# A change to a kernel

A Trainium2 kernel in raw Bass. Each change is traced through the code before it is run; then its result is given, and at the end why.

## The inputs

From the reference program:

~~~python
D_MODEL = 1024
BATCH = 1
SEQ = 512
DEPTH = 2
MIX_WIDTH = D_MODEL
PLE_DIM = 256
QBLOCK = 128
EPS = 1e-6
W_A = MIX_WIDTH // 4
POOL_WINDOWS = (2, 4, 8, 16)
N_POOL_GROUPS = 4
POOL_GC = W_A // N_POOL_GROUPS
W_B = MIX_WIDTH - W_A
DV_B = 128
H_B = W_B // DV_B
DK_B = DV_B // 2
B_ROT = DK_B // 4
ROPE_THETA = 500000.0
W_C = MIX_WIDTH // 2
DV_C = 128
H_C = W_C // DV_C
D_NOPE = 128
D_ROPE = 64
DQK_C = D_NOPE + D_ROPE
Q_LORA = 256
KV_LORA = 128
MLA_THETA = 10000.0
W_D = MIX_WIDTH - W_C
DK_D = 128
DV_D = 128
H_D = W_D // DV_D
CONV_K = 4
CHUNK = 64
CONV_CH = H_D * (2 * DK_D + DV_D)
EVEN_WIDTHS = (W_A, W_A, 2 * H_B * DK_B, 2 * H_B * DK_B, H_B * DV_B, W_B)
ODD_WIDTHS = (Q_LORA, KV_LORA, D_ROPE, W_C, CONV_CH, H_D, H_D, W_D)
N_MIXERS = 2
N_META = 16
BLOCK = 128
NEG_INF = -1e30
FOX_HEADS = 16
FOX_HEAD_DIM = D_MODEL // FOX_HEADS
FOX_IN = 3 * D_MODEL + FOX_HEADS
FOX_FORGET_BIAS = 2.0
HG_HEADS = 8
HG_KEY_DIM = 128
HG_VAL_DIM = D_MODEL // HG_HEADS
TOP_K = 2
def setup_inputs(seed=0):
    out = dict(first_inputs(seed))
    for name, value in second_inputs(seed + 1).items():
        if name != "x":
            out[name + "_2"] = value
    return out
def setup_inputs(seed=0):
    import zlib
    import numpy as np
    out = dict(_drawn_inputs(seed))
    spreads = {}
    factors = {'ev_pool_scale': 7.374,
     'ev_q_norm': 5.483,
     'ev_k_norm': 5.06,
     'ev_subln': 4.211,
     'od_q_a_norm': 8.0,
     'od_kv_a_norm': 8.0,
     'od_q_norm': 8.0,
     'od_k_norm': 8.0,
     'od_a_log': 2.766,
     'od_o_norm': 7.001,
     'meta_tokens_2': 3.446,
     'fox_norm_2': 6.846,
     'fox_b_f_2': 4.09,
     'fox_q_norm_2': 6.543,
     'fox_k_norm_2': 8.0,
     'hg_norm_2': 5.93,
     'hg_b_f_2': 29.049,
     'hg_lb_logits_2': 4.099,
     'hg_o_norm_2': 8.0,
     'moe_norm_2': 3.715,
     'moe_b_grp_2': 8.0,
     'moe_b_rt_2': 5.928}
    for name, (base, spread) in spreads.items():
        noise = np.random.default_rng([zlib.crc32(name.encode()), seed]).standard_normal(out[name].shape)
        drawn = base * np.exp(spread * noise) if base else spread * noise
        out[name] = jnp.asarray(drawn.astype(out[name].dtype))
    for name, factor in factors.items():
        out[name] = (out[name] * factor).astype(out[name].dtype)
    return out
~~~

## The kernel

This version passes the check below. Parts that the changes do not touch are left out, as marked.

~~~python
import math
import concourse.bass as bass
import numpy as np
from concourse import mybir
from contextlib import ExitStack
F32 = mybir.dt.float32
I32 = mybir.dt.int32
ALU = mybir.AluOpType
ACT = mybir.ActivationFunctionType
AX = mybir.AxisListType
P = 128
D = 1024
KD = D // P
SEQ, META = 512, 16
TOKENS = SEQ + META
EPS = 1e-6
TILES = [(0, META)] + [(META + P * i, P) for i in range(SEQ // P)]
NT = [(P * i, P) for i in range(4)] + [(SEQ, TOKENS - SEQ)]
XT = [1, 2, 3, 4]
ALLT = [0, 1, 2, 3, 4]
# ... lines 21 to 24 left out
DQK = DNOPE + DROPE
HD = 4
FH, FD = 16, 64
HG = 8
NEXP, GROUPS, EPG, DFF = 32, 4, 8, 512
ROWS = 64
OVER = 16
SLOTS = (NEXP + OVER) * ROWS
def host_constants():
    i = np.arange(P)
    c = {}
    c["identity"] = np.eye(P)
    c["power"] = np.full((P, 1), -0.5)
    c["causal"] = np.where(i[None, :] <= i[:, None], 0.0, NEG)
    c["future"] = np.where(i[None, :] <= i[:, None], 0.0, -NEG)
    c["tail_future"] = np.where((i[:, None] % 32 < 16) & (i[None, 0:16] > i[:, None] % 32), -NEG, 0.0)
    c["upto"] = (i[:, None] <= i[None, :])
    c["before"] = (i[:, None] < i[None, :])
    j = np.arange(32)
    pairs = lambda b: (j[:, None] // (2 * b) == j[None, :] // (2 * b)) & (j[:, None] // b % 2 == 0) & (j[None, :] // b % 2 == 1)
    c["masks"] = np.tile(np.concatenate([pairs(1 << n) for n in range(5)] + [np.eye(32)], 1), (4, 1))
    c["later"] = np.where(i[None, :] >= i[:, None], 0.0, NEG)
# ... lines 47 to 52 stand in the diff
    start = np.ones(TOKENS); start[[a for a, _ in TILES]] = 0
    c["carry"] = np.tile(start, (P, 1))
    t = np.arange(SEQ)
    c["pool"] = np.concatenate([np.repeat((1.0 / np.minimum(t + 1, w))[None], 64, 0) for w in (2, 4)] + [np.repeat((1.0 / np.minimum(t + 1, w))[None], 64, 0) for w in (8, 16)], 0).reshape(2, P, SEQ).transpose(1, 0, 2).reshape(P, 2 * SEQ)
    at, out = {}, []
    n = 0
    for k, v in c.items():
        at[k] = (n, v.shape[1])
        n += v.shape[1]
        out.append(v.astype(np.float32))
    return at, np.ascontiguousarray(np.concatenate(out, 1))
# ... lines 64 to 66 left out
    def up(self, step=1):
        self.count += step
        return self.sem, step
    def at(self, n):
        return self.sem, self.base + n
    def last(self):
        return self.at(self.count)
class Program:
    def __init__(self, nc, ctx, a, const_at):
        self.nc, self.ctx, self.a, self.const_at = nc, ctx, a, const_at
        self.signals = {}
        sb = lambda name, shape, dt=F32: ctx.enter_context(nc.sbuf_tensor(name, shape, dt))
        self.ring = sb("weight_ring", [P, 4, 4096])
        self.hT = sb("hidden_T", [P, KD, TOKENS])
        self.h = sb("hidden", [P, 5, D])
# ... lines 82 to 88 stand in the diff
        self.stop = 0
        self.chunks, self.slots, self.turns, self.earlier = [], [], [], []
        self.fed = 0
        self.ring_in = [self.sem(f"weights_in_{n}") for n in range(4)]
        self.used = {}
        self.gate_rows = nc.dram_tensor("forget_gate_rows", (FH, TOKENS), F32).ap()
        self.over_sems, self.gather_sems, self.gathers = [], [], 0
    def sem(self, name):
        return self.ctx.enter_context(self.nc.semaphore(name))
    def sig(self, *names):
        out = []
        for n in names:
            if n not in self.signals:
                self.signals[n] = Signal(self.sem(n))
            s = self.signals[n]
            s.base += s.count
            s.count = 0
            out.append(s)
        return out if len(out) > 1 else out[0]
    def c(self, name):
        a, w = self.const_at[name]
        return self.const[:, a:a + w]
    def gain(self, n):
        return self.gains[:, n * KD:(n + 1) * KD]
    def take(self, *shape):
        n = int(np.prod(shape))
        ap = self.arena[:, self.top:self.top + n]
        self.top += n
        assert self.top <= self.arena_cols, (self.top, self.arena_cols)
        if len(shape) == 2:
            ap = ap.rearrange("p (a b) -> p a b", a=shape[0])
        if len(shape) == 3:
            ap = ap.rearrange("p (a b c) -> p a b c", a=shape[0], b=shape[1])
        return ap
    def plan(self, src, kchunks, width, slot=None):
        n = len(self.chunks)
        slot = n % 4 if slot is None else slot
        earlier = [i for i in range(n) if self.slots[i] == slot]
        self.chunks.append((src, kchunks, width))
# ... lines 128 to 138 left out
    def feed(self, sp, upto):
        upto = min(upto, len(self.chunks))
        while self.fed < upto:
            n = self.fed
            src, k, w = self.chunks[n]
            if self.earlier[n] is not None:
                sp.wait_ge(*self.used[self.earlier[n]])
            sp.dma_start(self.weights(n), src.rearrange("(k p) w -> p k w", p=P)).then_inc(self.ring_in[self.slots[n]], 16)
# ... lines 147 to 149 left out
def stage_load(g):
    nc, a = g.nc, g.a
    loaded, angled, sined, chain, zeroed = g.sig("inputs_loaded", "angles_ready", "sines_ready", "vector_step", "padding_zeroed")
# ... lines 153 to 158 left out
    with nc.Block() as block:
# ... lines 160 to 174 left out
        def _(dve):
# ... lines 176 to 183 left out
            c2 = float(np.float32(TWO_PI - c1))
# ... lines 185 to 206 left out
def zero_expert_rows(g, sp):
# ... lines 208 to 211 left out
    rows = g.a["y_rows"][NEXP * ROWS:].rearrange("(p n) (two c) -> p (n two) c", p=P, c=512)
    sp.dma_start(rows, zeros.to_broadcast([P, OVER * ROWS // P * 2, 512])).then_inc(*g.x_rows_zeroed.up(16))
def inverse_root(g, pool, out, sums, scale, chain, done, times=None):
    g.nc.gpsimd.tensor_scalar(out, sums, scale, EPS, ALU.mult, ALU.add).then_inc(*chain.up())
# ... lines 216 to 223 left out
def stage_norm(g, tiles, gain, ring_upto, keep=None, ahead=None):
# ... lines 225 to 227 left out
    squared, rooted, scaled, transposed, moved, chain = g.sig("rows_squared", "norm_ready", "rows_scaled", "rows_transposed", "transposed_moved", "gpsimd_step")
    sq = g.take(2, D)
    rows = keep if keep is not None else g.take(2, D)
    nrows = 5 if keep is not None else 2
    ss, rs = g.take(5), g.take(5)
    normed = gain is not None
    with nc.Block() as block:
# ... lines 235 to 240 left out
        def _(act):
            if normed:
                def square(i):
                    t = tiles[i]
                    n = TILES[t][1]
                    if i >= 2:
                        act.wait_ge(*squared.last())
                    nc.scalar.activation(sq[0:n, 0, :], g.h[0:n, t, :], ACT.Square, accum_out=ss[0:n, i:i + 1]).then_inc(*squared.up())
                square(0)
                for i, t in enumerate(tiles):
# ... lines 251 to 257 left out
                    nc.scalar.activation(rows[0:n, i % nrows, :], g.h[0:n, t, :], ACT.Copy, scale=rs[0:n, i:i + 1]).then_inc(*scaled.up())
        @block.vector
        def _(dve):
            if normed:
                for i in range(1, len(tiles), 2):
# ... lines 263 to 265 left out
                    nc.vector.tensor_tensor_reduce(out=sq[r, 1, :], in0=g.h[r, tiles[i], :], in1=g.h[r, tiles[i], :], scale=1.0, scalar=0.0,
                                                   op0=ALU.mult, op1=ALU.add, accum_out=ss[r, i:i + 1]).then_inc(*squared_v.up())
            for i, t in enumerate(tiles):
                a, n = TILES[t]
                for half in range(2):
                    dve.wait_ge(*transposed.at(i + 1))
                    src = g.psum[:, 2 * (i % 2) + half, :].rearrange("p (c n) -> p c n", c=4)[:, :, 0:n]
                    dst = g.hT[:, 4 * half:4 * half + 4, a:a + n]
                    if normed:
                        nc.vector.tensor_tensor(dst, src, gain[:, 4 * half:4 * half + 4].unsqueeze(2).to_broadcast([P, 4, n]), ALU.mult).then_inc(*moved.up())
                    else:
                        nc.vector.tensor_copy(dst, src).then_inc(*moved.up())
        @block.gpsimd
        def _(pool):
            if normed:
                for i, t in enumerate(tiles):
                    n = TILES[t][1]
                    pool.wait_ge(*(squared_v if i % 2 else squared).at(i // 2 + 1))
                    inverse_root(g, pool, rs[0:n, i:i + 1], ss[0:n, i:i + 1], 1.0 / D, chain, rooted)
        @block.tensor
        def _(pe):
            for i, t in enumerate(tiles):
# ... lines 288 to 292 left out
                for c in range(KD):
                    src = rows[0:n, i % nrows, c * P:(c + 1) * P] if normed else g.h[0:n, t, c * P:(c + 1) * P]
                    last = nc.tensor.transpose(g.psum[:, 2 * (i % 2) + c // 4, (c % 4) * P:(c % 4) * P + n], src, g.c("identity")[0:n, 0:n])
                last.then_inc(*transposed.up())
    g.top = mark
def products(nc, out, left, right):
    for i, (l, r) in enumerate(zip(left, right)):
        last = nc.tensor.matmul(out, l, r, start=i == 0, stop=i == len(left) - 1)
    return last
def rows_by_weights(g, pe, out, t, chunk, kchunks=KD, src=None):
    a, n = TILES[t]
    src = g.hT if src is None else src
# ... lines 305 to 311 left out
def stage_out(g, tiles, chunks, ring_upto, src=None):
    nc = g.nc
    mark = g.top
    ready, added, padded, parted, gathered = g.sig("product_ready", "residual_added", "padding_zeroed", "parts_placed", "parts_ready")
    if 0 in tiles:
        few, part = g.take(KD, 32), g.take(2, P)
# ... lines 318 to 322 left out
    with nc.Block() as block:
        @block.tensor
        def _(pe):
            u = 0
            for n, (kind, half, t) in enumerate(units):
# ... lines 328 to 337 left out
                if kind == "whole":
                    rows_by_weights(g, pe, g.psum[:, u % 4, :], t, chunks[half], src=src).then_inc(*ready.up())
                else:
                    pe.wait_ge(*parted.at(half + 1))
                    for j in range(4):
                        last = nc.tensor.matmul(g.psum[0:META, u % 4, j * P:(j + 1) * P], g.c("identity")[:, 32 * j:32 * j + META], part[:, half, :], start=True, stop=True)
                    last.then_inc(*ready.up())
# ... lines 345 to 351 left out
        def _(pool):
            if 0 in tiles:
                nc.gpsimd.memset(few[:, :, META:], 0.0).then_inc(*padded.up())
                nc.gpsimd.tensor_copy(few[:, :, 0:META], g.hT[:, :, 0:META]).then_inc(*padded.up())
        @block.scalar
        def _(act):
            if 0 in tiles:
                for half in range(2):
                    act.wait_ge(*gathered.at(half + 1))
                    nc.scalar.activation(part[:, half, :], g.psum[:, 4, 0:P], ACT.Copy).then_inc(*parted.up())
        @block.vector
        def _(dve):
            u = 0
            for kind, half, t in units:
# ... lines 366 to 368 left out
                dve.wait_ge(*ready.at(u + 1))
# ... lines 370 to 373 left out
def stage_ple(g, layer, chunks, proj_chunk, ring_upto):
    nc = g.nc
    mark = g.top
    p_in, ready, gated, multiplied, added, proj_ready = g.sig("ple_input_loaded", "product_ready", "gate_ready", "gate_applied", "residual_added", "ple_product_ready")
# ... lines 378 to 380 left out
    with nc.Block() as block:
        @block.tensor
        def _(pe):
# ... lines 384 to 386 left out
            for half, chunk in enumerate(chunks):
                g.weights_wait(pe, chunk)
                for t in XT:
# ... lines 390 to 392 left out
                    rows_by_weights(g, pe, g.psum[:, u % 2, :], t, chunk).then_inc(*ready.up())
# ... lines 394 to 396 left out
                    products(nc, g.psum[:, 2 + u % 2, :], [pT[:, k, a - META:a - META + n] for k in range(2)], [w[:, k, 512 * half:512 * half + 512] for k in range(2)]).then_inc(*proj_ready.up())
# ... lines 398 to 405 left out
        def _(act):
            for u in range(8):
                act.wait_ge(*ready.at(u + 1))
# ... lines 409 to 427 left out
def stage_even_in(g, chunks, ring_upto):
    nc = g.nc
    ready, freed_a, freed_v, squared, summed, normed, rotated, transposed, placed, chain, gchain, gains_in, rooted = g.sig(
# ... lines 431 to 443 left out
    sq, qn = g.take(2, 384), g.take(2, 384)
    ss = g.take(2, 6)
# ... lines 446 to 468 left out
                    last = nc.tensor.transpose(g.psum[:, 6 + i % 2, j * P:(j + 1) * P], qn[:, i % 2, j * P:(j + 1) * P], g.c("identity"))
# ... lines 470 to 599 left out
class Pooling:
    def __init__(self, g):
        self.g = g
        self.loaded, self.zeroed, self.pooled, self.mixed, self.chain, self.done = g.sig(
            "pool_weights_loaded", "padding_zeroed", "pooled", "pool_product_ready", "gpsimd_step", "pool_gated")
        self.wp = g.take(2, P)
        self.scale = g.take(2)
# ... lines 607 to 619 left out
    def windows(self, pool):
        g, nc, s, chain, pooled = self.g, self.g.nc, self.s, self.chain, self.pooled
# ... lines 622 to 626 left out
        for n in range(2):
            src, dst = g.e_in[:, n, :], s[:, n, 0, :]
# ... lines 629 to 637 left out
            halves = [(0, 0), (64, 1)] if n == 0 else [(0, 0), (64, 1)]
# ... lines 639 to 644 left out
    def products(self, pe):
        pe.wait_ge(*self.loaded.at(96))
        for n in range(2):
            pe.wait_ge(*self.pooled.at(n + 1))
            products(self.g.nc, self.g.psum[:, 5 + 2 * n, :], [self.wp[:, n, :]], [self.s[:, n, 0, 16:]]).then_inc(*self.mixed.up())
# ... lines 650 to 654 left out
def stage_even_attention(g, ring_upto):
# ... lines 656 to 658 left out
    scored, peaked, expd, inverted, combined, turned, placed, mixed, taken, squared, rooted, rows_ready, rows_turned, rows_placed, chain, gchain, gated = g.sig(
# ... lines 660 to 687 left out
                    last = nc.tensor.transpose(g.psum[:, 4, k * P:(k + 1) * P], sc[:, j % 3, 0, k * P:(k + 1) * P], g.c("identity"))
# ... lines 689 to 700 left out
                    last = nc.tensor.transpose(g.psum[:, 7, c * P:(c + 1) * P], o[:, t % 2, (3 * half + c) * P:(3 * half + c + 1) * P], g.c("identity"))
# ... lines 702 to 775 left out
            def take(j):
                t, h = jobs[j]
                dve.wait_ge(*mixed.at(j + 1))
                if h == 0 and t >= 2:
                    dve.wait_ge(*rows_turned.at(2 * (t - 1)))
                v.tensor_scalar(o[:, t % 2, h * DVB:(h + 1) * DVB], mix_slot(j), inv[:, j % 6, 0:1], None, ALU.mult).then_inc(*taken.up())
# ... lines 782 to 809 left out
    up = [g.plan(g.a["od_w_uq"][0], 2, HC * DQK), g.plan(g.a["od_w_ukv"][0], 1, 1024)]
    out = [g.plan(g.a["od_w_out"][0][:, 512 * n:512 * n + 512], KD, 512) for n in range(2)]
    return chunks, up, out
def odd_layer(g, plans):
    chunks, up, out = plans
# ... lines 815 to 821 left out
    keep = g.top
# ... lines 823 to 833 left out
def stage_odd_in(g, chunks, ring_upto):
    nc = g.nc
    mark = g.top
    ready, freed_a, freed_v, zeroed, taps_in, convd, silud, chain = g.sig(
        "product_ready", "bank_read_by_scalar", "bank_read_by_vector", "padding_zeroed", "layer_vectors_loaded", "channels_convolved", "channels_activated", "vector_step")
    gates_in, exp_in, exps, logs, betas, gated, cumd, cum_read, decayed, squared, summed, rooted, gchain = g.sig(
# ... lines 840 to 843 left out
    sq = g.take(2, SEQ)
# ... lines 845 to 864 left out
    ones = g.c("upto")[:, P - 1:P]
# ... lines 866 to 1012 left out
def stage_mla_low(g, ring_upto):
# ... lines 1014 to 1016 left out
    loaded, squared, rooted, scaled, transposed, moved, gchain = g.sig("gains_loaded", "rows_squared", "norm_ready", "rows_scaled", "rows_transposed", "transposed_moved", "gpsimd_step")
    gain = g.take(3)
    junk, rows = g.take(4, 384), g.take(4, 384)
    ss = g.take(8)
# ... lines 1021 to 1028 left out
                    last = nc.tensor.transpose(g.psum[:, t % 2, c * P:(c + 1) * P], rows[:, t, c * P:(c + 1) * P], g.c("identity"))
# ... lines 1030 to 1056 left out
def stage_mla_up(g, up, ring_upto):
# ... lines 1058 to 1062 left out
    ready, copied, values_out, squared, summed, rooted, normed, rotated, transposed, placed, chain, gchain, gains_in = g.sig(
# ... lines 1064 to 1067 left out
    sq = g.take(2, 2, DQK)
    ss = g.take(4, 2)
    rope = g.take(4, 64)
    units = [("q", t, half) for t in range(4) for half in range(2)] + [("k", t, half) for t in range(4) for half in range(2)]
    with nc.Block() as block:
# ... lines 1073 to 1079 left out
                    nc.tensor.transpose(g.psum[:, 4 + i % 2, j * P:(j + 1) * P], b[:, i % 4, j, 0:128], g.c("identity"))
                    last = nc.tensor.transpose(g.psum[0:64, 4 + i % 2, 256 + j * P:256 + (j + 1) * P], b[:, i % 4, j, 128:DQK], g.c("identity"))
# ... lines 1082 to 1107 left out
        def _(act):
            def place(i):
                kind, t, half = units[i]
                cols = slice(t * P, (t + 1) * P)
# ... lines 1112 to 1170 left out
    scored, peaked, expd, turned, placed, mixed, rows_turned, rows_placed, chain, taken = g.sig(
        "scores_ready", "row_peaks", "probabilities", "heads_transposed", "heads_placed",
        "mixed_ready", "rows_transposed", "rows_placed", "vector_step", "mixed_taken")
# ... lines 1174 to 1191 left out
                nc.tensor.matmul(bank[:, t * P:cw(t)], g.c("identity"), g.c("causal"), start=False, stop=True).then_inc(*scored.up())
# ... lines 1193 to 1198 left out
                    last = nc.tensor.transpose(g.psum[:, 2 + j % 2, k * P:(k + 1) * P], pr[:, j % 2, k * P:(k + 1) * P], g.c("identity"))
# ... lines 1200 to 1211 left out
                    last = nc.tensor.transpose(g.psum[:, 6 + t % 2, c * P:(c + 1) * P], o[:, t % 2, c * P:(c + 1) * P], g.c("identity"))
# ... lines 1213 to 1257 left out
            def take(j):
                t, h = jobs[j]
                dve.wait_ge(*mixed.at(j + 1))
                if h == 0 and t >= 2:
                    if t - 1 > 0:
                        dve.wait_ge(*rows_turned.at(t - 1))
                s = total[:, j % 2:j % 2 + 1]
                v.reciprocal(s, s).then_inc(*chain.up())
                dve.wait_ge(*chain.last())
                v.scalar_tensor_tensor(o[:, t % 2, h * P:(h + 1) * P], g.psum[:, 4 + j % 2, 0:P], s, g.o_cgate[:, t, h * P:(h + 1) * P], ALU.mult, ALU.mult).then_inc(*taken.up())
# ... lines 1268 to 1279 left out
def stage_delta(g, ring_upto):
# ... lines 1281 to 1286 left out
    level_prod, t_prod, u_prod, xs, ts, us, lows, placed, zeroed, chain, gchain = g.sig(
        "level_product", "inverse_product", "inverse_T_product", "reduced", "inverse", "inverse_T", "scan_product", "diagonals_placed",
        "padding_zeroed", "vector_step", "gpsimd_step")
    gains_in, gated, keys_by_state, queries_by_state, rests, solved, news, upds, state = g.sig(
        "gains_loaded", "gate_applied", "scores_ready", "product_ready", "scan_step", "mixed_ready", "mixed_taken", "updates_ready", "state_ready")
    mixed, started, outs, squared, rooted, normed, rows_turned, rows_placed = g.sig(
# ... lines 1293 to 1301 left out
    S, r, vn = (cut(shared, 512 * n, HD, P) for n in range(3))
# ... lines 1303 to 1318 left out
    bank = lambda x, n: 2 * x + (n + 1) % 2
# ... lines 1320 to 1322 left out
    ones = g.c("upto")[:, P - 1:P].to_broadcast([P, P])
    eye = g.c("masks")[:, 160:192]
# ... lines 1325 to 1707 left out
def stage_fox_in(g, forget, chunks, ring_upto):
    nc = g.nc
    ready, freed_a, freed_v, squared, summed, rooted, normed, transposed, placed, chain, gchain, gains_in = g.sig(
        "product_ready", "bank_read_by_scalar", "bank_read_by_vector", "heads_squared", "heads_summed", "norm_ready", "heads_normed",
        "heads_transposed", "heads_placed", "vector_step", "gpsimd_step", "gains_loaded")
    logits, gate, achain, cum_ready, cum_stored, padded, scaled_gain = g.sig(
# ... lines 1714 to 1720 left out
    sq, qn = g.take(2, 512), g.take(2, 512)
    ss = g.take(2, 8)
# ... lines 1723 to 1725 left out
    x, y, ones = (g.take(TOKENS)[0:FH, :] for _ in range(3))
# ... lines 1727 to 1740 left out
    with nc.Block() as block:
        @block.tensor
        def _(pe):
# ... lines 1744 to 1748 left out
                    last = nc.tensor.transpose(g.psum[:, 6 + i % 2, j * P:(j + 1) * P], qn[:, i % 2, j * P:(j + 1) * P], g.c("identity"))
# ... lines 1750 to 1753 left out
            products(nc, logit[:, 512:1024], w, [g.hT[:, k, 16:] for k in range(KD)]).then_inc(*logits.up())
            g.chunk_used(forget, logits)
            i = 0
            for u, (kind, c, t) in enumerate(units):
# ... lines 1758 to 1763 left out
                if t == 4:
                    pe.wait_ge(*padded.at(2))
                    few_rows_by_weights(nc, g.psum[:, u % NB, 0:P], few, wc).then_inc(*ready.up())
                else:
                    products(nc, g.psum[:, u % NB, :], [g.hT[:, k, a:a + n] for k in range(KD)], [wc[:, k, :] for k in range(KD)]).then_inc(*ready.up())
# ... lines 1769 to 1796 left out
        def _(act):
            def place(i):
# ... lines 1799 to 1802 left out
                if t == 4:
                    n = dst.shape[2] - SEQ
                    src = g.psum[:, 6 + i % 2, 0:P].rearrange("p (h n) -> p h n", h=4)[:, :, 0:n]
                else:
                    src = g.psum[:, 6 + i % 2, :].rearrange("p (h n) -> p h n", h=4)
                nc.scalar.activation(dst[:, 4 * (c % 2):4 * (c % 2) + 4, a:a + n], src, ACT.Copy).then_inc(*placed.up())
            act.wait_ge(*gate.at(2))
            nc.scalar.activation(ones, ones, ACT.Exp, scale=-1.0).then_inc(*achain.up())
            act.wait_ge(*gate.at(3))
            nc.scalar.activation(ones, ones, ACT.Ln).then_inc(*achain.up())
            for u, (kind, c, t) in enumerate(units):
                act.wait_ge(*ready.at(u + 1))
                bank = g.psum[:, u % NB, 0:size(t)]
                if kind in "qk":
                    if u - 1 > 0:
                        act.wait_ge(*summed.at(u - 1))
                    nc.scalar.activation(sq[:, u % 2, 0:size(t)], bank, ACT.Square).then_inc(*squared.up())
                else:
                    dst = v_few[:, c - 4, :] if t == 4 else g.f_v[:, t, 512 * (c - 4):512 * (c - 3)]
                    nc.scalar.activation(dst, bank, ACT.Copy).then_inc(*freed_a.up())
# ... lines 1823 to 1825 left out
        def _(pool):
            nc.gpsimd.memset(few[:, :, 16:], 0.0).then_inc(*padded.up())
            nc.gpsimd.tensor_copy(few[:, :, 0:16], g.hT[:, :, SEQ:]).then_inc(*padded.up())
# ... lines 1829 to 1834 left out
        def _(dve):
# ... lines 1836 to 1838 left out
            dve.wait_ge(*logits.at(1))
# ... lines 1840 to 1843 left out
            v.tensor_tensor(ones, x, y, ALU.max).then_inc(*gate.up())
            dve.wait_ge(*achain.at(1))
            v.tensor_scalar(ones, ones, 1.0, None, ALU.add).then_inc(*gate.up())
            dve.wait_ge(*achain.at(2))
            v.scalar_tensor_tensor(x, x, 0.0, ones, ALU.min, ALU.subtract).then_inc(*chain.up())
            dve.wait_ge(*chain.last())
            v.memset(ones, 1.0).then_inc(*chain.up())
            dve.wait_ge(*chain.last())
            v.tensor_tensor_scan(y, ones, x, 0.0, ALU.mult, ALU.add).then_inc(*cum_ready.up())
            dve.wait_ge(*scaled_gain.at(1))
            for i, (kind, c, t) in enumerate(qk):
                w, n = size(t), size(t) // FD
                dve.wait_ge(*squared.at(i + 1))
                v.tensor_reduce(ss[:, i % 2, 0:n], heads(sq[:, i % 2, 0:w]), AX.X, ALU.add).then_inc(*summed.up())
# ... lines 1858 to 1861 left out
                v.tensor_tensor(buf, heads(g.psum[:, i % NB, 0:w]), ss[:, i % 2, 0:n].unsqueeze(2).to_broadcast([P, n, FD]), ALU.mult).then_inc(*freed_v.up())
# ... lines 1863 to 1871 left out
def stage_fox_attention(g):
# ... lines 1873 to 1888 left out
    with nc.Block() as block:
        @block.tensor
        def _(pe):
            mm, tr = nc.tensor.matmul, nc.tensor.transpose
            def scores(j):
# ... lines 1894 to 1911 left out
                for m in range(2):
                    mm(bank(m)[:, t * P:cw(t)], g.c("identity"), g.c("future"), start=False, stop=True).then_inc(*scored.up())
            def turn(j):
# ... lines 1915 to 1919 left out
                if kind == "tail":
# ... lines 1921 to 1923 left out
                    tr(g.psum[0:16, 5, 0:P], wide(j)[:, SEQ:TOKENS], g.c("identity")).then_inc(*turned.up())
# ... lines 1925 to 1968 left out
        def _(act):
            for j in range(N + 3):
                if j < N:
                    kind, p, t = jobs[j]
                    if kind == "tail":
                        act.wait_ge(*peaked.at(2 * j + 2))
                        nc.scalar.activation(wide(j), wide(j), ACT.Exp, bias=peak[:, j % 4, 0:1], scale=-1.0, accum_out=total[:, j % 4, 0:1]).then_inc(*expd.up(2))
                    else:
                        for m in range(2):
                            act.wait_ge(*peaked.at(2 * j + m + 1))
                            s = sc[:, j % 4, m, 0:cw(t)]
                            nc.scalar.activation(s, s, ACT.Exp, bias=peak[:, j % 4, m:m + 1], scale=-1.0, accum_out=total[:, j % 4, m:m + 1]).then_inc(*expd.up())
                if j >= 3:
# ... lines 1982 to 1986 left out
                    nc.scalar.activation(pT[:, (j - 3) % 2, 0, 0:w], g.psum[:, 4, 0:w], ACT.Copy).then_inc(*placed_a.up())
# ... lines 1988 to 1998 left out
        def _(dve):
            v = nc.vector
            def peaks(j):
# ... lines 2002 to 2005 left out
                if kind == "tail":
# ... lines 2007 to 2010 left out
                    v.tensor_tensor_reduce(out=wide(j), in0=flat(j), in1=row, scale=1.0, scalar=3e38, op0=ALU.add, op1=ALU.min, accum_out=peak[:, j % 4, 0:1]).then_inc(*peaked.up(2))
# ... lines 2012 to 2014 left out
                for m in range(2):
                    dve.wait_ge(*scored.at(2 * j + m + 1))
                    v.tensor_tensor_reduce(out=sc[:, j % 4, m, 0:cw(t)], in0=g.psum[:, 2 * (j % 2) + m, 0:cw(t)], in1=g.f_row[:, 2 * (p % 2) + m, 0:cw(t)], scale=1.0, scalar=3e38,
                                           op0=ALU.add, op1=ALU.min, accum_out=peak[:, j % 4, m:m + 1]).then_inc(*peaked.up())
# ... lines 2019 to 2031 left out
            def evict(j):
                kind, p, t = jobs[j]
                if kind == "tail" and p == TAILS - 1:
                    dve.wait_ge(*mixed.at(j + 1))
                    v.tensor_copy(g.hT[:, :, SEQ:], g.psum[:, 6, 0:P].rearrange("p (c n) -> p c n", c=KD)).then_inc(*evicted.up())
                if kind == "pair" and t == 3:
                    dve.wait_ge(*mixed.at(j + 1))
                    v.tensor_copy(g.hT[:, p, 0:SEQ], g.psum[:, 6 + p % 2, :]).then_inc(*evicted.up())
# ... lines 2040 to 2049 left out
class ExpertWeights:
    def __init__(self, g, layer):
        self.up = [g.ring[:, 0:2, :].rearrange("p a (k n) -> p (a k) n", k=4), g.take(KD, D)]
# ... lines 2053 to 2065 left out
class Router:
    def __init__(self, g, layer):
        self.layer, self.a = layer, g.a
        self.w = g.take(KD, GROUPS + NEXP)
        self.bias = g.take(GROUPS + NEXP)
        self.loaded = g.sig("router_loaded")
    def load(self, sp):
        w, bias, a, n = self.w, self.bias, self.a, self.layer
        sp.dma_start(w[:, :, 0:GROUPS], a["moe_w_grp_2"][n].rearrange("(k p) n -> p k n", p=P), allow_slow_non_contiguous=True).then_inc(*self.loaded.up(16))
        sp.dma_start(w[:, :, GROUPS:], a["moe_w_rt_2"][n].rearrange("(k p) n -> p k n", p=P)).then_inc(*self.loaded.up(16))
        sp.dma_start(bias[:, 0:GROUPS], a["moe_b_grp_2"][n:n + 1].to_broadcast([P, GROUPS])).then_inc(*self.loaded.up(16))
        sp.dma_start(bias[:, GROUPS:], a["moe_b_rt_2"][n:n + 1].to_broadcast([P, NEXP])).then_inc(*self.loaded.up(16))
def moe_layer(g, layer, ring_upto):
    g.top = 0
    keep = g.take(5, D)
    gw = g.take(2, 5)
    dest = g.take(2, 5).bitcast(I32)
    over = g.take(OVER + 1).bitcast(I32)
# ... lines 2084 to 2086 left out
    tiles = XT if layer else ALLT
    stage_route(g, tiles, g.gain(4 + layer), keep, router, weights, gw, dest, over)
    stage_experts(g, layer, over, weights)
    g.top = 5 * D + 64
    stage_combine(g, tiles, gw, dest, ring_upto)
    g.top = 0
def stage_route(g, tiles, gain, keep, router, weights, gw, dest, over):
    nc = g.nc
    mark = g.top
# ... lines 2096 to 2109 stand in the diff
    pick = g.take(T, NEXP)
    el, e2 = g.take(T, EPG), g.take(T, EPG)
# ... lines 2112 to 2120 stand in the diff
    bc = lambda ap, n: ap.unsqueeze(2).to_broadcast([P, T, n])
    row = lambda ap, n: ap.unsqueeze(1).to_broadcast([P, T, n])
# ... lines 2123 to 2131 stand in the diff
            router.load(sp)
            weights.first_pair(sp)
        @block.tensor
        def _(pe):
            def turn(i):
                n = TILES[tiles[i]][1]
                pe.wait_ge(*scaled.at(i + 1))
                if i >= 2:
                    pe.wait_ge(*moved.at(2 * (i - 1)))
                for c in range(KD):
                    last = nc.tensor.transpose(g.psum[:, 2 * (i % 2) + c // 4, (c % 4) * P:(c % 4) * P + n], keep[0:n, i, c * P:(c + 1) * P], g.c("identity")[0:n, 0:n])
                last.then_inc(*transposed.up())
# ... lines 2144 to 2150 stand in the diff
            if lo_t == 0:
                turn(2)
                route(1)
                turn(3)
                route(0)
                route(2)
                turn(4)
            else:
                route(0)
                turn(2)
                route(1)
# ... lines 2162 to 2180 stand in the diff
                    square(i + 2)
# ... lines 2182 to 2187 stand in the diff
            nc.scalar.activation(ex, ex, ACT.Exp).then_inc(*gate_exp.up())
        @block.gpsimd
        def _(pool):
            for i, t in enumerate(tiles):
                n = TILES[t][1]
                pool.wait_ge(*(squared_v if i % 2 else squared).at(i // 2 + 1))
                inverse_root(g, pool, rs[0:n, i:i + 1], ss[0:n, i:i + 1], 1.0 / D, pchain, rooted)
            pool.wait_ge(*g.x_rows_zeroed.at(32))
            pool.wait_ge(*placed.at(1))
            for k in range(2):
                for i, t in enumerate(tiles):
                    n = TILES[t][1]
                    nc.gpsimd.indirect_dma_start(out=g.a["x_rows"], out_offset=bass.IndirectOffsetOnAxis(ap=dest[0:n, k, t:t + 1], axis=0),
                                                 in_=keep[0:n, i, :], in_offset=None).then_inc(*sent.up(16))
            pool.wait_ge(*sent.last())
        @block.vector
        def _(dve):
            v = nc.vector
            TT, TS, STT = v.tensor_tensor, v.tensor_scalar, v.scalar_tensor_tensor
            def step():
                dve.wait_ge(*chain.last())
            def first(onehot, values, peak, n):
                TT(onehot, values, bc(peak, n), ALU.is_equal).then_inc(*chain.up())
# ... lines 2211 to 2215 left out
                TT(onehot, row(g.c("iota")[:, 0:n], n), bc(idx, n), ALU.is_equal).then_inc(*chain.up())
                step()
            def move(i):
                a, n = TILES[tiles[i]]
                for half in range(2):
                    dve.wait_ge(*transposed.at(i + 1))
                    src = g.psum[:, 2 * (i % 2) + half, :].rearrange("p (c n) -> p c n", c=4)[:, :, 0:n]
                    TT(g.hT[:, 4 * half:4 * half + 4, a:a + n], src, gain[:, 4 * half:4 * half + 4].unsqueeze(2).to_broadcast([P, 4, n]), ALU.mult).then_inc(*moved.up())
            for i in range(1, T, 2):
# ... lines 2225 to 2237 stand in the diff
            v.tensor_reduce(gm, G, AX.X, ALU.max).then_inc(*chain.up())
            step()
            TT(gs, G, bc(gm, GROUPS), ALU.subtract).then_inc(*gated.up())
            first(goh, G, gm, GROUPS)
            if lo_t == 0:
                TS(goh[:, 0, :], goh[:, 0, :], g.c("leading"), None, ALU.mult).then_inc(*chain.up())
                step()
            groups = goh.unsqueeze(3).to_broadcast([P, T, GROUPS, EPG])
            within = lambda o: o.unsqueeze(2).to_broadcast([P, T, GROUPS, EPG])
            grid = lambda ap: ap.rearrange("p t (g e) -> p t g e", g=GROUPS)
            TT(grid(pick), grid(L[:, :, GROUPS:]), groups, ALU.mult).then_inc(*chain.up())
            step()
            v.tensor_reduce(el, pick.rearrange("p t (g e) -> p t e g", g=GROUPS), AX.X, ALU.add).then_inc(*chain.up())
            step()
            v.tensor_reduce(m1, el, AX.X, ALU.max).then_inc(*chain.up())
            step()
            first(o1, el, m1, EPG)
            STT(e2, o1, -3e38, el, ALU.mult, ALU.add).then_inc(*chain.up())
            step()
            v.tensor_reduce(m2, e2, AX.X, ALU.max).then_inc(*chain.up())
            step()
            first(o2, e2, m2, EPG)
            TT(ex, m2, m1, ALU.subtract).then_inc(*gated.up())
# ... lines 2261 to 2272 stand in the diff
            step()
            v.tensor_reduce(ovb, bg, AX.X, ALU.add).then_inc(*chain.up())
            v.tensor_reduce(rank, t1, AX.X, ALU.add).then_inc(*chain.up())
            step()
            v.tensor_tensor_scan(inc, one, ovb, 0.0, ALU.mult, ALU.add).then_inc(*chain.up())
            step()
            TT(obase, inc, ovb, ALU.subtract).then_inc(*chain.up())
            step()
            TS(obase, obase, float(ROWS), float(NEXP * ROWS - ROWS), ALU.mult, ALU.add).then_inc(*chain.up())
            step()
            TT(t1, OH, experts(obase), ALU.mult).then_inc(*chain.up())
# ... lines 2284 to 2286 left out
            TT(hi, hi, lo, ALU.subtract).then_inc(*chain.up())
            step()
            STT(hi, rank, float(ROWS), hi, ALU.is_ge, ALU.mult).then_inc(*chain.up())
            TT(lo, lo, rank, ALU.add).then_inc(*chain.up())
            step()
            TT(lo, lo, hi, ALU.add).then_inc(*chain.up())
# ... lines 2293 to 2301 left out
            TT(gw[:, 1, lo_t:], gw[:, 0, lo_t:], ex, ALU.mult).then_inc(*chain.up())
            bo = big.rearrange("p (j e) -> p j e", j=OVER)
            TT(bo, inc.unsqueeze(1).to_broadcast([P, OVER, NEXP]), g.c("overs").unsqueeze(2).to_broadcast([P, OVER, NEXP]), ALU.is_le).then_inc(*chain.up())
            step()
            v.tensor_reduce(ovf[:, 0:OVER], bo, AX.X, ALU.add).then_inc(*chain.up())
            step()
            TS(ovf[:, 0:OVER], ovf[:, 0:OVER], float(NEXP - 1), None, ALU.min).then_inc(*chain.up())
            v.tensor_copy(ovf[:, OVER:], inc[:, NEXP - 1:]).then_inc(*chain.up())
# ... lines 2310 to 2313 left out
def stage_experts(g, layer, over, weights):
# ... lines 2315 to 2321 left out
    up, down = weights.up, weights.down
    x = g.hT[:, 0:2, 0:512]
    xT = g.hT[:, 2:4, 0:512].rearrange("p a (k r) -> p a k r", k=4)
    s = g.hT[:, 6, 0:256]
    act_ = g.hT[:, 6, 256:512]
    aT = g.hT[:, 7, 0:256].rearrange("p (j r) -> p j r", j=2)
    y = [g.take(512), g.take(512)]
    xr, yr = g.a["x_rows"], g.a["y_rows"]
    PAIRS = NEXP // 2
    def load_rows(sp, blk, rows):
        return sp.dma_start(x[0:rows, :, :], xr[bass.ds(blk * ROWS, rows)].rearrange("r (a c) -> r a c", a=2))
    def tensor_rows():
        for c in range(KD):
            last = nc.tensor.transpose(g.psum[:, c // 4, (c % 4) * P:(c % 4 + 1) * P], x[:, c // 4, (c % 4) * P:(c % 4 + 1) * P], g.c("identity"))
# ... lines 2336 to 2346 left out
    def tensor_hidden():
        for j in range(2):
            last = nc.tensor.transpose(g.psum[:, 4, j * P:(j + 1) * P], act_[:, j * P:(j + 1) * P], g.c("identity"))
# ... lines 2350 to 2360 left out
    with nc.Block() as block:
# ... lines 2362 to 2390 left out
        def _(act):
            with act.Fori(0, PAIRS) as i:
                for n in range(2):
# ... lines 2394 to 2396 left out
                    nc.scalar.activation(aT.rearrange("p j r -> p (j r)"), g.psum[:, 4, 0:256], ACT.Copy).then_inc(h_placed.sem, 1)
# ... lines 2398 to 2415 left out
    for sig in (x_in, *up_in[0], *up_in[1], *dn_in):
        sig.count = 16 * PAIRS
    x_turned.count = x_placed.count = PAIRS
    for sig in (up_ready, hid, silu, h_turned, h_placed, dn_ready, y_placed):
        sig.count = NEXP
    for sig in y_free:
        sig.count = 1 + 32 * PAIRS
# ... lines 2423 to 2425 left out
    with nc.Block() as block:
        def each(eng, body):
            count = eng.value_load(over[0:1, OVER:OVER + 1], min_val=0, max_val=OVER)
# ... lines 2429 to 2433 left out
        def _(sp):
            def body(j):
                e = sp.value_load(over[0:1, bass.ds(j, 1)], min_val=0, max_val=NEXP - 1)
                sp.wait_ge(done, j + 1)
                load_rows(sp, j + NEXP, ROWS).then_inc(rows_l, 16)
# ... lines 2439 to 2458 left out
        def _(act):
            def body(j):
# ... lines 2461 to 2463 left out
                nc.scalar.activation(aT.rearrange("p j r -> p (j r)"), g.psum[:, 4, 0:256], ACT.Copy).then_inc(hp, 1)
# ... lines 2465 to 2533 left out
def stage_hg(g, chunks, out):
    nc = g.nc
    ready, freed, vfreed, loaded, bound, exps, sig, kept, logs, chain, cumd = g.sig(
# ... lines 2537 to 2541 left out
    kturned, kplaced, upds, state, outs, squared, rooted, gchain, normed, gated, fin, moved, activated = g.sig(
# ... lines 2543 to 2551 left out
    A, kT, on, S, kTm, osq = cut(s3, 0, 2, SEQ), cut(s3, 1024, 2, SEQ), cut(s3, 2048, 2, SEQ), cut(s3, 3072, 2, P), cut(s3, 3328, 2, P), cut(s3, 3584, 4, P)
# ... lines 2553 to 2560 left out
    bank = lambda n: g.psum[:, n, :]
    four = lambda ap: ap.rearrange("p (t n) -> p t n", t=4)
    levels = g.psum[:, 2:4, :].rearrange("p b n -> p (b n)")
    halves = lambda ap, n: ap.rearrange("p (g two b) -> p g two b", two=2, b=1 << n)
# ... lines 2565 to 2570 left out
    for it, more in dense.items():
# ... lines 2572 to 2594 left out
    with nc.Block() as block:
        @block.tensor
        def _(pe):
# ... lines 2598 to 2661 left out
            def scan(h, c):
                cols = slice(h * P, (h + 1) * P)
# ... lines 2664 to 2756 left out
        def _(act):
            def evict(u):
# ... lines 2759 to 2770 left out
                else:
                    nc.scalar.activation(g_g[:, x - 1, 512 * c:512 * c + 512], bank(u % 2), ACT.Copy).then_inc(*freed.up())
                    if x == 4:
                        act.wait_ge(*freed.last())
                        part = g_g[:, :, 512 * c:512 * c + 512]
# ... lines 2776 to 3017 left out
    at, constants = host_constants()
# ... lines 3019 to 3035 left out
~~~

## The check

Each version is built for the chip and then run in the instruction-level simulator with its race detector on. The run must end, and the outputs must be finite and agree with the reference within bounds. A version can fail by a data race, a semaphore race, a deadlock, NaN or inf, wrong values, a read of memory that it has not written, or a refusal by the build. The simulator fills memory that was never written with NaN and refuses most reads of bytes that still belong to an earlier tile. The race detector takes semaphore waits and drains, with what follows from them, as order. Queue order serves between TensorE's matmuls and transposes, except in the row-tile case below; on another engine it does not order a compute instruction's write after an earlier compute instruction's read, whatever the distance. It also counts as data races, when nothing orders them, two engines on one PSUM bank and 32-partition quadrant, reads included; two matmuls from different row tiles of one tiling mode into one bank and quadrant; and two Pool instructions in which different Q7 cores both read or both write the same 16 partitions, the cores being counted from each operand's start partition. A wait on an engine's compute instruction covers its earlier compute instructions. Most reads of SBUF or PSUM bytes last written under another tensor's name are refused, padding included.

## Change 1, to the kernel above

~~~diff
--- before.py
+++ after.py
@@ -47,6 +47,8 @@
     c["freq"] = np.tile(np.concatenate([500000.0 ** (-np.arange(8) * 2.0 / 16), 10000.0 ** (-np.arange(32) * 2.0 / 64)]), (P, 1))
     c["iota"] = np.tile(np.arange(NEXP, dtype=np.float64), (P, 1))
     c["iota_far"] = c["iota"] + 1000.0
+    c["halves"] = np.tile(np.eye(64, GROUPS + NEXP), (2, 1))
+    c["fresh"] = np.tile(np.arange(NEXP * len(TILES)) % len(TILES) > 0, (P, 1))
     c["leading"] = (i[:, None] < META)
     c["steps"] = np.tile(ROWS * np.arange(1, 9, dtype=np.float64), (P, 1))
     c["overs"] = np.tile(np.arange(OVER, dtype=np.float64), (P, 1))
@@ -82,7 +84,7 @@
         self.const = sb("constants", [P, const_at["pool"][0]])
         self.small = sb("small", [P, 1024])
         self.gains = sb("norm_gains", [P, 6 * KD])
-        self.arena_cols = 24760
+        self.arena_cols = 24560
         self.arena = sb("arena", [P, self.arena_cols])
         self.psum = ctx.enter_context(nc.psum_tensor("psum", [P, 8, 512], F32))
         self.top = 0
@@ -2096,14 +2098,16 @@
     squared_v = g.sig("rows_squared_by_vector")
     squared, rooted, scaled, transposed, moved, pchain = g.sig("rows_squared", "norm_ready", "rows_scaled", "rows_transposed", "transposed_moved", "gpsimd_step")
     loaded = router.loaded
+    taken_v, taken_a, back, blank = g.sig("bank_read_by_vector", "bank_read_by_scalar", "heads_transposed", "rows_zeroed")
     ready, chain, gated, gate_exp, counted, counts_ready, placed, sent = g.sig(
         "product_ready", "vector_step", "exp_inputs", "gate_exps", "assignments_ready", "counts_ready", "logits_placed", "rows_sent")
     NL = GROUPS + NEXP
     lo_t, T = tiles[0], len(tiles)
     w, bias = router.w, router.bias
-    sq = g.take(2, D)
     ss, rs = g.take(5), g.take(5)
     L = g.take(T, NL)
+    turned_logits = g.take(T, P)
+    runs = g.take(NEXP, len(TILES))
     one = g.take(NEXP)
     gs, ge, goh = g.take(T, GROUPS), g.take(T, GROUPS), g.take(T, GROUPS)
     gm, gsum = g.take(T), g.take(T)
@@ -2112,9 +2116,9 @@
     o1, o2 = g.take(T, EPG), g.take(T, EPG)
     m1, m2, ex, den, idx = (g.take(T) for _ in range(5))
     OH = g.take(2, T, NEXP)
-    both = g.take(T, NEXP)
+    by_expert = g.take(NEXP, len(TILES))
     ovb, inc, base, obase = (g.take(NEXP) for _ in range(4))
-    big = g.take(OVER * NEXP)
+    big = turned_logits.rearrange("p t n -> p (t n)")[:, 0:OVER * NEXP]
     t1 = g.take(2, T, NEXP)
     rank, lo, hi = (g.take(2, T) for _ in range(3))
     ovf = g.take(OVER + 1)
@@ -2123,9 +2127,13 @@
     twice = lambda ap: ap.unsqueeze(1).to_broadcast([P, 2, T, NEXP])
     experts = lambda ap: ap.unsqueeze(1).unsqueeze(1).to_broadcast([P, 2, T, NEXP])
     ones = g.c("upto")[:, P - 1:P].to_broadcast([P, P])
-    logits = g.psum[:, 4, 0:T * NL].rearrange("p (t n) -> p t n", t=T)
-    C = g.psum[:, 5, 0:T * NEXP].rearrange("p (t e) -> p t e", t=T)
-    cnt = g.psum[:, 6, 0:NEXP]
+    part = [slice(0, NL), slice(64, 64 + NL)]
+    logits = g.psum[:, 6, 0:T * NL].rearrange("p (t n) -> p t n", t=T)
+    C_by_expert = g.psum[:, 7, 0:len(TILES) * NEXP].rearrange("p (e t) -> p e t", e=NEXP)
+    C = C_by_expert[:, :, 0:T].rearrange("p e t -> p t e")
+    cnt = g.psum[:, 5, 0:NEXP]
+    sides = [(slice(0, T - 1), g.psum[:, 4, 0:(T - 1) * P].rearrange("p (t n) -> p t n", n=P)),
+             (slice(T - 1, T), g.psum[:, 5, 0:P].rearrange("p (t n) -> p t n", n=P))]
     with nc.Block() as block:
         @block.sync
         def _(sp):
@@ -2144,7 +2152,16 @@
             def route(i):
                 a, n = TILES[tiles[i]]
                 pe.wait_ge(*moved.at(2 * (i + 2 if n < P else i + 1)))
-                products(nc, logits[:, i, :], [g.hT[:, k, a:a + P] for k in range(KD)], [w[:, k, :] for k in range(KD)]).then_inc(*ready.up())
+                out = sides[1][1][:, 0, :] if i == T - 1 else sides[0][1][:, i, :]
+                for k in range(KD):
+                    last = nc.tensor.matmul(out[part[k % 2], :], w[:, k, :], g.hT[:, k, a:a + P], start=k < 2, stop=k >= KD - 2)
+                last.then_inc(*ready.up())
+            def turn_back(side):
+                pe.wait_ge(*taken_v.at(side + 1))
+                pe.wait_ge(*taken_a.at(side + 1))
+                for i in range(T)[sides[side][0]]:
+                    last = nc.tensor.matmul(logits[:, i, :], turned_logits[0:64 + NL, i, :], g.c("halves")[0:64 + NL, :], start=True, stop=True)
+                last.then_inc(*back.up())
             turn(0)
             turn(1)
             pe.wait_ge(*loaded.at(64))
@@ -2162,19 +2179,24 @@
                 turn(3)
             route(T - 2)
             route(T - 1)
+            turn_back(0)
+            turn_back(1)
             pe.wait_ge(*counted.at(1))
-            nc.tensor.matmul(C, g.c("before"), both, start=True, stop=False)
-            for i in range(T - 1):
-                later = T - 1 - i
-                nc.tensor.matmul(C[:, i + 1:, :], ones, both[:, i:i + 1, :].to_broadcast([P, later, NEXP]), start=False, stop=i == T - 2)
-            products(nc, cnt, [ones] * T, [both[:, i, :] for i in range(T)]).then_inc(*counts_ready.up())
+            nc.tensor.matmul(C_by_expert, g.c("before"), by_expert, start=True, stop=False)
+            pe.wait_ge(*counted.at(2))
+            nc.tensor.matmul(cnt, ones, runs[:, :, len(TILES) - 1], start=True, stop=True).then_inc(*counts_ready.up())
+            nc.tensor.matmul(C_by_expert[:, :, 1:], ones, runs[:, :, 0:len(TILES) - 1], start=False, stop=True).then_inc(*counts_ready.up())
         @block.scalar
         def _(act):
             def square(i):
                 n = TILES[tiles[i]][1]
                 if i >= 2:
                     act.wait_ge(*squared.last())
-                nc.scalar.activation(sq[0:n, 0, :], g.h[0:n, tiles[i], :], ACT.Square, accum_out=ss[0:n, i:i + 1]).then_inc(*squared.up())
+                nc.scalar.activation(keep[0:n, i, :], g.h[0:n, tiles[i], :], ACT.Square, accum_out=ss[0:n, i:i + 1]).then_inc(*squared.up())
+            def take(side):
+                act.wait_ge(*ready.at(T - 1 + side))
+                cols, src = sides[side]
+                nc.scalar.activation(turned_logits[part[1], cols, :], src[part[1], :, :], ACT.Copy).then_inc(*taken_a.up())
             square(0)
             for i, t in enumerate(tiles):
                 if i % 2 == 0 and i + 2 < T:
@@ -2182,6 +2204,8 @@
                 n = TILES[t][1]
                 act.wait_ge(*rooted.at(i + 1))
                 nc.scalar.activation(keep[0:n, i, :], g.h[0:n, t, :], ACT.Copy, scale=rs[0:n, i:i + 1]).then_inc(*scaled.up())
+            take(0)
+            take(1)
             act.wait_ge(*gated.at(1))
             nc.scalar.activation(ge, gs, ACT.Exp).then_inc(*gate_exp.up())
             act.wait_ge(*gated.at(2))
@@ -2225,13 +2249,22 @@
                 r = slice(0, TILES[tiles[i]][1])
                 if i >= 3:
                     dve.wait_ge(*squared_v.last())
-                v.tensor_tensor_reduce(out=sq[r, 1, :], in0=g.h[r, tiles[i], :], in1=g.h[r, tiles[i], :], scale=1.0, scalar=0.0,
+                v.tensor_tensor_reduce(out=keep[r, i, :], in0=g.h[r, tiles[i], :], in1=g.h[r, tiles[i], :], scale=1.0, scalar=0.0,
                                        op0=ALU.mult, op1=ALU.add, accum_out=ss[r, i:i + 1]).then_inc(*squared_v.up())
             v.memset(one, 1.0).then_inc(*chain.up())
+            v.memset(by_expert, 0.0).then_inc(*chain.up())
+            v.memset(turned_logits[32:64, :, :], 0.0).then_inc(*blank.up())
             TS(base, g.c("iota"), float(ROWS), None, ALU.mult).then_inc(*chain.up())
+            def take(side):
+                dve.wait_ge(*ready.at(T - 1 + side))
+                cols, src = sides[side]
+                dve.wait_ge(*blank.at(1))
+                v.tensor_copy(turned_logits[part[0], cols, :], src[part[0], :, :]).then_inc(*taken_v.up())
             for i in range(T):
                 move(i)
-            dve.wait_ge(*ready.at(T))
+            take(0)
+            take(1)
+            dve.wait_ge(*back.at(2))
             TT(L, logits, row(bias, NL), ALU.add).then_inc(*chain.up())
             step()
             G = L[:, :, 0:GROUPS]
@@ -2261,12 +2294,14 @@
             for k, o in enumerate((o1, o2)):
                 TT(grid(OH[:, k, :, :]), groups, within(o), ALU.mult).then_inc(*chain.up())
             step()
-            TT(both, OH[:, 0, :, :], OH[:, 1, :, :], ALU.add).then_inc(*counted.up())
+            TT(by_expert[:, :, 0:T].rearrange("p e t -> p t e"), OH[:, 0, :, :], OH[:, 1, :, :], ALU.add).then_inc(*counted.up())
+            dve.wait_ge(*counted.at(1))
+            v.tensor_tensor_scan(runs.rearrange("p e t -> p (e t)"), g.c("fresh"), by_expert.rearrange("p e t -> p (e t)"), 0.0, ALU.mult, ALU.add).then_inc(*counted.up())
             TT(t1, OH, experts(base), ALU.mult).then_inc(*chain.up())
             step()
             v.tensor_reduce(lo, t1, AX.X, ALU.add).then_inc(*chain.up())
             step()
-            dve.wait_ge(*counts_ready.at(1))
+            dve.wait_ge(*counts_ready.at(2))
             bg = big[:, 0:NEXP * 8].rearrange("p (e j) -> p e j", e=NEXP)
             TT(bg, cnt.unsqueeze(2).to_broadcast([P, NEXP, 8]), g.c("steps").unsqueeze(1).to_broadcast([P, NEXP, 8]), ALU.is_gt).then_inc(*chain.up())
             TT(t1, OH, twice(C), ALU.mult).then_inc(*chain.up())
~~~

### Trace

1. The diff, in order.
 - Constants gain `halves` [128, 36] and `fresh` [128, 160].
 - `arena_cols` goes from 24760 to 24560.
 - New signals are `taken_v`, `taken_a`, `back` and `blank`. `sq`, `both` and the separate `big` go; `turned_logits`, `runs` and `by_expert` come.
 - Logits move to bank 6, C to bank 7, cnt to bank 5, and `sides` occupies banks 4 and 5.
 - PE: `route` writes transposed halves, `turn_back` is new, and the counting uses three matmuls.
 - ACT and DVE: squares go into `keep`, and each has a `take`.
 - DVE: memsets, a scan, and waits on `back.at(2)` and `counts_ready.at(2)`.

2. Space. The constants grow by 196 columns, 784 bytes. The arena shrinks by 800 bytes, from 99040 to 98240, both multiples of 32. Rounding the constants to 32 adds at most 800, so SBUF does not grow. Inside route at T=5: -2048 + 640 + 160 - 512 = -1760 columns. Other stages' arena peaks rest on left-out lines. "pool" stays the last constant, so `const_at["pool"][0]` covers both new ones.

3. Is `keep` safe as scratch for squares? `square(i)` writes `keep[0:n, i, :]`, and the later ACT Copy overwrites it. The Copy waits `rooted.at(i+1)`, and Pool raises that after `squared.at(i//2+1)` (i=0,2,4 give 1,2,3) or `squared_v` (i=1,3 give 1,2). Both the ACT and the DVE write are therefore complete before the Copy. PE reads `keep` only after `scaled.at(i+1)`.

4. `route`. Stationary `w[:, k, :]` is [128, 36], moving hT is [128, 128], and the output is [36, 128] at partition 0 for even k and 64 for odd k. `start=k < 2` gives k=0 and k=1 one first_mm each. The Trainium skill's PSUM page makes the zero region bank × written quadrants: 0-1 for even, 2-3 for odd. The two open groups do not clear each other. All four even products accumulate, as do the odd ones, and k=6,7 stop. Starting tile i+1 in bank 4 clears only bits; tile i is already complete and keeps its data. All row tiles span 128 rows, so no row-tile conflict arises. Side 0 is 4×128 = 512 fp32, exactly one bank.

5. Does `ready.at(T-1)` mean side 0 is complete? At T=5 the issue order is 1, 0, 2, 3, 4, so the fourth increment follows tiles 0 to 3. At T=4 it is 0, 1, 2, 3, and the third covers 0 to 2. `ready.at(T)` covers side 1. For tile 0, columns 0:128 need tiles 0 and 1 moved: `moved.at(4)`. That is the wait it has.

6. Bank conflicts at `take`. DVE reads partitions 0:36, quadrants 0-1. ACT reads 64:100, quadrants 2-3. Same bank, different quadrants, so both may run together. While side 0 is read from bank 4, PE may write bank 5; while side 1 is read from bank 5, `turn_back(0)` writes bank 6.

7. `turned_logits` rows 0:100 are read by `turn_back`. Rows 0:36 come from DVE, 64:100 from ACT, and 36:64 from `memset(turned_logits[32:64...])`. Rows 32:36 are written twice on DVE; `dve.wait_ge(*blank.at(1))` orders that. `taken_v` covers the memset for PE, and `taken_a` covers ACT. `halves` has ones at (r, r) and (64+r, r) for r<36, and zero rows 36:63. Each result is even half plus odd half, [token, 36], which is the logit. Start=True per tile in bank 6 leaves earlier data intact, and DVE waits for `back` 2.

8. `big` aliases the first 512 columns of `turned_logits`; at T=4 that is the whole of it. DVE writes `bg` after `back.at(2)`, which follows PE's reads and, through PE's waits, ACT's writes. No reader is overtaken.

9. Counting. `by_expert` [32, 5] is zeroed with a chain increment, and many `step()` waits lie before the TT writes columns 0:T. Column 4 stays zero at T=4. The scan waits `counted.at(1)`. Its state is multiplied by `fresh`, which is 0 at t=0 of each expert, so `runs[e,t]` is the inclusive sum over t. For values b0,b1,b2 the outputs are b0, b0+b1, b0+b1+b2, and the next expert restarts.

10. Is C right? The first matmul gives strictly earlier partitions of the same tile over 160 columns with start. The last adds `ones` × `runs[:, :, 0:4]` to columns t=1..4, the sum over tiles 0..t-1. Those bits were set by the first one; the cnt matmul between them starts a group in bank 5, which leaves bank 7's bits alone. cnt uses `runs[..., 4]`, the total for either T. This equals the old arithmetic.

11. Is bank 5 free for cnt? PE passed `taken_v.at(2)` and `taken_a.at(2)` in `turn_back(1)`, so both readers have finished. PE waits `counted.at(2)` before reading `runs`. DVE waits `counts_ready` 2, both increments coming from in-order matmuls, before reading cnt and C. `twice(C)` is three free dimensions with strides 0, 1, 5, legal for a tensor_tensor input, and the other input is SBUF.

12. Deadlock? DVE finishes every `move` before `take(0)`; PE's routes need only `moved` and `loaded`; ACT's takes follow all scaled copies. `turn_back` needs takes that need only `ready` and, on DVE, `blank`. The chain has no cycle. The name "rows_zeroed" would matter if `g.x_rows_zeroed` used it, since `sig` rebases; the creating line is left out and nothing printed shows a clash.

13. Weighing. No printed line yields a fault. The riskiest new access is ACT and DVE together reading one bank, closed by the disjoint quadrants of `part`; next is cnt reusing bank 5, closed by `taken_v` and `taken_a` at 2. What remains open is unseen: arena peaks elsewhere and the signal name. The forecast is a pass.

Verdict before the run: it passes the check (chance of passing: 84 in 100).

### Result

The version passed the check. It also gave the right result on a Trainium2 chip.

## Why change 1 passed

A near version failed with a data race:

~~~text
PsumBankConflict: PSUM bank conflict (core 0): PE WRITE(psum) and the earlier PE WRITE(psum) both use PSUM bank 6, partitions 0-31, and nothing orders them: the earlier instruction is PE instruction #3841 and engine PE is only synchronized with PE instructions through #3832. PSUM collision: two Tensor Engine matmuls from different row tiles (stationary operands at SBUF partitions 0 and 64, tiling mode 64x128) write the same PSUM bank quadrant (partitions 0-127 and 0-127) without ordering. The PE array runs different row tiles of one tiling mode concurrently; on trn2 this is NRT error 1004 (PSUM_COLLISION) at 4 or more fp32 columns per matmul and silently wrong sums at 1-2 columns.
[cut]
~~~

From that version to this one (the hunks that bear on the fault; one other is left out):

~~~diff
--- before.py
+++ after.py
@@ -48,4 +48,5 @@
     c["iota"] = np.tile(np.arange(NEXP, dtype=np.float64), (P, 1))
     c["iota_far"] = c["iota"] + 1000.0
+    c["halves"] = np.tile(np.eye(64, GROUPS + NEXP), (2, 1))
     c["fresh"] = np.tile(np.arange(NEXP * len(TILES)) % len(TILES) > 0, (P, 1))
     c["leading"] = (i[:, None] < META)
@@ -2098,5 +2099,5 @@
     squared, rooted, scaled, transposed, moved, pchain = g.sig("rows_squared", "norm_ready", "rows_scaled", "rows_transposed", "transposed_moved", "gpsimd_step")
     loaded = router.loaded
-    taken_v, taken_a, back = g.sig("bank_read_by_vector", "bank_read_by_scalar", "heads_transposed")
+    taken_v, taken_a, back, blank = g.sig("bank_read_by_vector", "bank_read_by_scalar", "heads_transposed", "rows_zeroed")
     ready, chain, gated, gate_exp, counted, counts_ready, placed, sent = g.sig(
         "product_ready", "vector_step", "exp_inputs", "gate_exps", "assignments_ready", "counts_ready", "logits_placed", "rows_sent")
@@ -2160,6 +2161,5 @@
                 pe.wait_ge(*taken_a.at(side + 1))
                 for i in range(T)[sides[side][0]]:
-                    for m in range(2):
-                        last = nc.tensor.matmul(logits[:, i, :], turned_logits[part[m], i, :], g.c("identity")[part[m], part[m]], start=m == 0, stop=m == 1)
+                    last = nc.tensor.matmul(logits[:, i, :], turned_logits[0:64 + NL, i, :], g.c("halves")[0:64 + NL, :], start=True, stop=True)
                 last.then_inc(*back.up())
             turn(0)
@@ -2254,8 +2254,10 @@
             v.memset(one, 1.0).then_inc(*chain.up())
             v.memset(by_expert, 0.0).then_inc(*chain.up())
+            v.memset(turned_logits[32:64, :, :], 0.0).then_inc(*blank.up())
             TS(base, g.c("iota"), float(ROWS), None, ALU.mult).then_inc(*chain.up())
             def take(side):
                 dve.wait_ge(*ready.at(T - 1 + side))
                 cols, src = sides[side]
+                dve.wait_ge(*blank.at(1))
                 v.tensor_copy(turned_logits[part[0], cols, :], src[part[0], :, :]).then_inc(*taken_v.up())
             for i in range(T):
~~~

The place most likely to break was `turn_back`, which adds the even and odd halves of the logits, held at partitions 0:36 and 64:100 of `turned_logits`. The near version added them with two matmuls into one slice of `logits` in bank 6. Their stationary operands were `turned_logits[part[m], i, :]`, starting at partitions 0 and 64. The message names exactly that: row tiles 0 and 64, tiling mode 64x128, bank 6, nothing ordering them. The rule is in the message and in the Trainium skill's PSUM page: different row tiles of one tiling mode may not write one bank and quadrant unordered, and queue order does not serve there.

This version issues one matmul per tile, `turned_logits[0:64 + NL, i, :]` against `g.c("halves")[0:64 + NL, :]`. It spans 100 rows, more than a 64-row tile, so the sum over both halves happens inside one instruction. Row r and row 64+r of `halves` both select column r.

The wider contraction also reads rows 36:64, which no copy writes. `v.memset(turned_logits[32:64, :, :], 0.0)` supplies them. `dve.wait_ge(*blank.at(1))` orders the overlap at rows 32:36, and `taken_v` carries the memset to the tensor engine.

The trace in hindsight. The steps nearest to this fault are 4 and 7; step 13 rested the forecast on the points of steps 6 and 11. Step 4 cleared the open groups in `route`, including their row tiles. Step 7 traced who writes rows 0:100 and why `halves` gives the sum. Neither asked which row tile the `turn_back` matmul uses, although that is the risk the near version failed on; step 13 ranked the two-engine read of one bank first instead. Step 2 on other arena peaks and step 12 on the "rows_zeroed" name rested on left-out lines; the pass settles that neither fails the check.

To carry over. When partial sums held at different start partitions are added in PSUM, check whether separate matmuls would fall in different row tiles of one bank and quadrant. If one taller matmul joins them, check that every row in the gap is written before it is read.
